# A change to a kernel

A Trainium2 kernel in Tile. Each change is traced through the code before it is run; then its result is given, and at the end why.

## The reference

~~~python
import math
import jax, jax.numpy as jnp
from jax import lax
import numpy as np
D_MODEL = 1024
BATCH = 1
SEQ = 2048
DEPTH = 1
HEAD_DIM = 64
ATTN_WIDTH = D_MODEL // 2
CONV_WIDTH = D_MODEL // 4
POOL_WIDTH = D_MODEL // 4
MIX_WIDTH = ATTN_WIDTH + CONV_WIDTH + POOL_WIDTH
N_Q_HEADS = ATTN_WIDTH // HEAD_DIM
N_KV_HEADS = 2
KV_WIDTH = N_KV_HEADS * HEAD_DIM
CONV_K = 3
POOL_WINDOWS = (2, 4, 8, 16)
POOL_GROUP = POOL_WIDTH // len(POOL_WINDOWS)
IN_WIDTH = ATTN_WIDTH + 2 * KV_WIDTH + 3 * CONV_WIDTH + POOL_WIDTH
D_FF = 4 * D_MODEL
WINDOW = 128
BLOCK = 128
N_BUCKETS = 32
MAX_DISTANCE = 128
EPS = 1e-6
NEG = -1e30
kernel_name = "hymba_style_conv_swa_pool_hybrid"
def rmsnorm(x, g):
    xf = x.astype(jnp.float32)
    y = xf * lax.rsqrt(jnp.mean(xf * xf, axis=-1, keepdims=True) + EPS)
    return (y * g.astype(jnp.float32)).astype(x.dtype)
def t5_causal_bucket(dist):
    n = jnp.maximum(dist, 0)
    max_exact = N_BUCKETS // 2
    nf = jnp.maximum(n, 1).astype(jnp.float32)
    large = max_exact + (jnp.log(nf / max_exact) / math.log(MAX_DISTANCE / max_exact)
                         * (N_BUCKETS - max_exact)).astype(jnp.int32)
    large = jnp.minimum(large, N_BUCKETS - 1)
    return jnp.where(n < max_exact, n, large)
def sliding_window_attention(q, k, v, sinks, rel_bias):
    B, S = q.shape[0], q.shape[1]
    nb = S // BLOCK
    G = N_Q_HEADS // N_KV_HEADS
    qb = q.reshape(B, nb, BLOCK, N_KV_HEADS, G, HEAD_DIM)
    kb = k.reshape(B, nb, BLOCK, N_KV_HEADS, HEAD_DIM)
    vb = v.reshape(B, nb, BLOCK, N_KV_HEADS, HEAD_DIM)
    pad = ((0, 0), (1, 0), (0, 0), (0, 0), (0, 0))
    k_band = jnp.concatenate([jnp.pad(kb, pad)[:, :-1], kb], axis=2)
    v_band = jnp.concatenate([jnp.pad(vb, pad)[:, :-1], vb], axis=2)
    scale = 1.0 / math.sqrt(HEAD_DIM)
    scores = jnp.einsum('bnqhgd,bnkhd->bnhgqk', qb, k_band).astype(jnp.float32) * scale
    qi = jnp.arange(BLOCK, dtype=jnp.int32)[:, None] + BLOCK
    kj = jnp.arange(2 * BLOCK, dtype=jnp.int32)[None, :]
    dist = qi - kj
    bias = rel_bias.astype(jnp.float32)[t5_causal_bucket(dist)]
    bias = jnp.transpose(bias, (2, 0, 1)).reshape(N_KV_HEADS, G, BLOCK, 2 * BLOCK)
    band_ok = (dist >= 0) & (dist < WINDOW)
    kpos = jnp.arange(nb, dtype=jnp.int32)[:, None] * BLOCK - BLOCK + kj
    valid = band_ok[None] & (kpos >= 0)[:, None, :]
    scores = jnp.where(valid[None, :, None, None], scores + bias, NEG)
    sink = sinks.astype(jnp.float32).reshape(1, 1, N_KV_HEADS, G, 1, 1)
    m = jnp.maximum(jnp.max(scores, axis=-1, keepdims=True), sink)
    p = jnp.exp(scores - m)
    denom = jnp.sum(p, axis=-1, keepdims=True) + jnp.exp(sink - m)
    probs = (p / denom).astype(v.dtype)
    out = jnp.einsum('bnhgqk,bnkhd->bnqhgd', probs, v_band)
    return out.reshape(B, S, ATTN_WIDTH)
def short_conv_mixer(b_gate, c_gate, hc, conv_w):
    u = c_gate * hc
    y = lax.conv_general_dilated(
        u, conv_w[:, None, :].astype(u.dtype), window_strides=(1,),
        padding=[(CONV_K - 1, 0)], dimension_numbers=('NWC', 'WIO', 'NWC'),
        feature_group_count=CONV_WIDTH)
    return b_gate * y
def multiscale_pool_mixer(p, pool_w, pool_scale):
    B, S = p.shape[0], p.shape[1]
    pf = p.astype(jnp.float32)
    cs = jnp.pad(jnp.cumsum(pf, axis=1), ((0, 0), (1, 0), (0, 0)))
    t = jnp.arange(S, dtype=jnp.int32)
    means = []
    for gi, w in enumerate(POOL_WINDOWS):
        csg = cs[:, :, gi * POOL_GROUP:(gi + 1) * POOL_GROUP]
        upper = csg[:, 1:]
        lower = jnp.pad(csg, ((0, 0), (w - 1, 0), (0, 0)))[:, :S]
        count = jnp.minimum(t + 1, w).astype(jnp.float32)[None, :, None]
        means.append((upper - lower) / count)
    pooled = jnp.concatenate(means, axis=-1) - pf
    pooled = pooled.reshape(B, S, len(POOL_WINDOWS), POOL_GROUP)
    mixed = jnp.einsum('bsgc,gcd->bsgd', pooled, pool_w.astype(jnp.float32)).reshape(B, S, POOL_WIDTH)
    return (mixed * pool_scale.astype(jnp.float32)).astype(p.dtype)
def setup_inputs(seed: int = 0) -> dict:
    key = jax.random.key(seed)
    ks = jax.random.split(key, 14)
    f32 = jnp.float32
    nrm = lambda k, shape, s: jax.random.normal(k, shape, f32) * s
    return {
        "x": nrm(ks[0], (BATCH, SEQ, D_MODEL), 1.0),
        "norm1": 1.0 + nrm(ks[1], (DEPTH, D_MODEL), 0.02),
        "w_in": nrm(ks[2], (DEPTH, D_MODEL, IN_WIDTH), D_MODEL ** -0.5),
        "conv_w": nrm(ks[3], (DEPTH, CONV_K, CONV_WIDTH), CONV_K ** -0.5),
        "sinks": nrm(ks[4], (DEPTH, N_Q_HEADS), 0.5),
        "pool_w": nrm(ks[5], (DEPTH, len(POOL_WINDOWS), POOL_GROUP, POOL_GROUP), POOL_GROUP ** -0.5),
        "pool_scale": 1.0 + nrm(ks[6], (DEPTH, POOL_WIDTH), 0.02),
        "w_out": nrm(ks[7], (DEPTH, MIX_WIDTH, D_MODEL), MIX_WIDTH ** -0.5),
        "norm2": 1.0 + nrm(ks[8], (DEPTH, D_MODEL), 0.02),
        "w1": nrm(ks[9], (DEPTH, D_MODEL, D_FF), D_MODEL ** -0.5),
        "w2": nrm(ks[10], (DEPTH, D_FF, D_MODEL), D_FF ** -0.5),
        "rel_bias": nrm(ks[11], (N_BUCKETS, N_Q_HEADS), 0.2),
        "final_norm": 1.0 + nrm(ks[12], (D_MODEL,), 0.02),
    }
def reference(x, norm1, w_in, conv_w, sinks, pool_w, pool_scale, w_out, norm2, w1, w2, rel_bias, final_norm):
    splits = np.cumsum([ATTN_WIDTH, KV_WIDTH, KV_WIDTH, CONV_WIDTH, CONV_WIDTH, CONV_WIDTH]).tolist()
    for l in range(DEPTH):
        h = rmsnorm(x, norm1[l])
        proj = h @ w_in[l]
        q, k, v, b_gate, c_gate, hc, p = jnp.split(proj, splits, axis=-1)
        attn_out = sliding_window_attention(q, k, v, sinks[l], rel_bias)
        conv_out = short_conv_mixer(b_gate, c_gate, hc, conv_w[l])
        pool_out = multiscale_pool_mixer(p, pool_w[l], pool_scale[l])
        mixed = jnp.concatenate([attn_out, conv_out, pool_out], axis=-1)
        x = x + mixed @ w_out[l]
        h2 = rmsnorm(x, norm2[l])
        x = x + jnp.square(jax.nn.relu(h2 @ w1[l])) @ w2[l]
    return rmsnorm(x, final_norm)
_drawn_inputs = setup_inputs
def setup_inputs(seed=0):
    import zlib
    import numpy as np
    out = dict(_drawn_inputs(seed))
    spreads = {}
    factors = {'norm1': 3.039,
     'sinks': 64.0,
     'pool_scale': 30.387,
     'norm2': 13.27,
     'rel_bias': 3.468,
     'final_norm': 8.313}
    for name, (base, spread) in spreads.items():
        noise = np.random.default_rng([zlib.crc32(name.encode()), seed]).standard_normal(out[name].shape)
        drawn = base * np.exp(spread * noise) if base else spread * noise
        out[name] = __import__('jax').numpy.asarray(drawn.astype(out[name].dtype))
    for name, factor in factors.items():
        out[name] = (out[name] * factor).astype(out[name].dtype)
    return out
~~~

## The kernel

This version passes the check below. Parts that the changes do not touch are left out, as marked.

~~~python
import math
from contextlib import ExitStack
import numpy as np
import concourse.bass as bass
import concourse.tile as tile
from concourse import mybir
from concourse._compat import with_exitstack
from concourse.masks import make_identity
F32 = mybir.dt.float32
F32R = mybir.dt.float32r
I32 = mybir.dt.int32
AF = mybir.ActivationFunctionType
ALU = mybir.AluOpType
AX = mybir.AxisListType
PSUM = bass.MemoryType.PSUM
DRAM = bass.MemoryType.DRAM
P = 128
D = 1024
KC = D // P
S = 2048
T = 512
NB = S // T
HD = 64
NH = 8
NKV = 2
DFF = 4096
NBUCKET = 32
MAXDIST = 128
WINDOW = 128
EPS = 1e-6
NEG = -1e30
# ... lines 32 to 37 stand in the diff
PIW = 32
PIC = 34
PSK = PIC + 32
NPAR = PSK + NH
IN_ORDER = (4, 0, 1, 5, 2, 3, 12, 13, 8, 10, 6, 9, 11, 7)
# ... lines 43 to 56 stand in the diff
def tile_trunk(
    ctx: ExitStack,
    tc: tile.TileContext,
    xT: bass.AP,
    win: bass.AP,
    wout: bass.AP,
    w1: bass.AP,
    w2: bass.AP,
# ... lines 65 to 68 left out
    outT: bass.AP,
):
    nc = tc.nc
    pe, act, dve, gp, sp = nc.tensor, nc.scalar, nc.vector, nc.gpsimd, nc.sync
    cst = ctx.enter_context(tc.tile_pool(name="cst", bufs=1, side="left"))
    wp = ctx.enter_context(tc.tile_pool(name="wp", bufs=2, side="left"))
    dr = ctx.enter_context(tc.tile_pool(name="dr", bufs=1, space=DRAM))
# ... lines 76 to 169 stand in the diff
        while len(parts) <= min(i + ahead, len(plan) - 1):
            w_split()
        flush()
        return parts[i]
    def flush():
        while late:
            late.pop(0)()
    def mm3(ps, hi, lo, xh, xl, first, last):
        pe.matmul(ps, hi, xh, start=first, stop=False)
        pe.matmul(ps, hi, xl, start=False, stop=False)
        pe.matmul(ps, lo, xh, start=False, stop=last)
    prm = cst.tile([P, NPAR], F32, name="prm")
    ident = cst.tile([P, P], F32, name="ident")
# ... lines 183 to 189 stand in the diff
    pB, sB = opened("pB", bufs=1, side="left")
    ps_mm, s1 = opened("ps_mm", bufs=3, space=PSUM)
    ps_sc, s2 = opened("ps_sc", bufs=1, space=PSUM)
    ps_tr, s3 = opened("ps_tr", bufs=2, space=PSUM)
    ps_av, s4 = opened("ps_av", bufs=1, space=PSUM)
    def tmp(name):
# ... lines 196 to 207 stand in the diff
        dve.tensor_scalar(
            out=y.bitcast(I32), in0=t.bitcast(I32), scalar1=-0.5, scalar2=1597463007.0,
            op0=ALU.mult, op1=ALU.add,
        )
        for it in range(3):
            dve.tensor_tensor(out=t, in0=y, in1=y, op=ALU.mult)
            dve.tensor_tensor(out=t, in0=t, in1=v, op=ALU.mult)
            dve.scalar_tensor_tensor(
                out=(r if it == 2 else y), in0=t, scalar=1.5, in1=y, op0=ALU.add, op1=ALU.mult
            )
    def row_store(r, a, t0, w, psp, tag, name, t):
        n = r.shape[-1]
        ps = psp.tile([P, T], F32, tag=tag, name=f"pr_{name}")
        pe.transpose(ps[:n, :P], r, ident)
        t = t[:n, :P]
        act.copy(t, ps[:n, :P])
        m, rest = w // P, w % P
        row = rows[a][:, t0 : t0 + w]
        def store():
            sp.dma_start(row[:, : m * P].rearrange("o (n u) -> (o n) u", n=m), t[:m])
            if rest:
                sp.dma_start(row[:, m * P :], t[m : m + 1, P - rest :])
        late.append(store)
    def row_load(out, a, t0):
        w = out.shape[-1]
        sp.dma_start(out, rows[a][:, t0 : t0 + w].to_broadcast([P, w]))
    def bcast(r, w, psp, tag, name):
        ps = psp.tile([P, T], F32, tag=tag, name=f"pbc_{name}")[:, :w]
        for j, o in enumerate(starts(w)):
            a = j * P - o
            pe.matmul(ps[:, j * P : o + P], r[:, j : j + 1].to_broadcast([P, P]), ident[:, a:], start=True, stop=True)
        return ps
    xr, xhl, rbs, nacc = {}, {}, {}, {}
    def norm_load(b, k):
        t = pA.tile([P, T], F32, tag="xr", name=f"xr{b}_{k}", bufs=KC)
        sp.dma_start(t, xT[k * P : (k + 1) * P, b * T : (b + 1) * T])
        xr[b, k] = t
    def norm_square(b, k, eng):
        if k == 0:
            nacc[b] = pB.tile([P, T], F32, tag="acc", name=f"acc{b}")
            act.activation(nacc[b], xr[b, k], AF.Square)
            return
        sq = tmp(f"sq{b}_{k}")
        act.activation(sq, xr[b, k], AF.Square)
        eng.tensor_tensor(out=nacc[b], in0=nacc[b], in1=sq, op=ALU.add)
# ... lines 253 to 259 stand in the diff
            act.copy(rbs[b], bcast(nr[b], T, ps_tr, "tr", f"n1_{b}"))
        else:
            row_load(rbs[b], "n1", b * T)
    def norm_apply(b, k):
        if k == 0:
            xhl[b] = (
                pA.tile([P, KC, T], F32R, tag="xh", name=f"xh{b}"), pA.tile([P, KC, T], F32R, tag="xl", name=f"xl{b}")
            )
        xh, xl = xhl[b]
        g = prm[:, PG1 + k : PG1 + k + 1]
        if b == 0:
            act.activation(xh[:, k], xr[b, k], AF.Copy, scale=g)
            dve.scalar_tensor_tensor(
                out=xl[:, k], in0=xr[b, k], scalar=g, in1=f32(xh[:, k]), op0=ALU.mult, op1=ALU.subtract
            )
            return
        hf = tmp(f"hf{b}_{k}")
        dve.scalar_tensor_tensor(out=hf, in0=xr[b, k], scalar=g, in1=rbs[b], op0=ALU.mult, op1=ALU.mult)
        act.copy(xh[:, k], hf)
        dve.tensor_tensor(out=xl[:, k], in0=hf, in1=f32(xh[:, k]), op=ALU.subtract)
    dve.memset(ones, 1.0 / D)
    warm = cst.tile([P, 1], F32, name="warm")
    act.dma_start(prm, par)
    act.activation(warm, ones, AF.Exp)
    for k in range(KC):
# ... lines 285 to 290 stand in the diff
            norm_apply(0, k)
        if k < 6:
            w_split(dve)
        if k >= 2:
            norm_square(0, k - 2, gp)
    bias = pA.tile([P, NH, 2 * P], F32, name="bias")
    def build_bias():
        oh = pA.tile([P, ELEN], F32, tag="pth", name="oh", bufs=3)
        rl = pA.tile([P, NH], F32, name="rl")
        gp.memset(oh, 0.0)
        gp.memset(rl, 1.0)
        sp.dma_start(oh[0 : NBUCKET + 1], oneh)
        sp.dma_start(rl[0:NBUCKET], rel)
        ps = ps_tr.tile([P, T], F32, tag="tr", name="pse")
# ... lines 305 to 323 left out
    VV = pA.tile([P, 5, NKV, P], F32R, name="VV")
# ... lines 325 to 331 left out
    def start_first(tiles):
        ws = [(w_next(0), w_next(0)) for _ in tiles]
        xh, xl = xhl[0]
        pss = [ps_mm.tile([P, T], F32, tag="mm", name=f"pj0_{i}") for i in tiles]
        for step in range(KC + 2 * len(tiles) - 2):
            for n, (w, ps) in enumerate(zip(ws, pss)):
                k = step - 2 * n
                if 0 <= k < KC:
                    hi, lo = w[k // HC]
                    mm3(ps, hi[:, k % HC], lo[:, k % HC], xh[:, k], xl[:, k], k == 0, k == KC - 1)
        first.update(zip(tiles, pss))
    def proj(b, i, mid=None, bank=None):
# ... lines 344 to 346 left out
        else:
            xh, xl = xhl[b]
            ps = ps_mm.tile([P, T], F32, tag="mm", name=f"pj{b}_{i}") if bank is None else bank
            for k in range(KC):
                if k % HC == 0:
                    hi, lo = w_next()
# ... lines 353 to 378 left out
    def do_v(b, ps):
# ... lines 380 to 384 left out
        pt = ps_tr.tile([P, T], F32, tag="tr", name=f"pvt{b}")
# ... lines 386 to 388 left out
        for g in range(NKV):
            hi, lo = VV[:, 1:5, g, g * HD : (g + 1) * HD], VV[:, 1:5, g, (1 - g) * HD : (2 - g) * HD]
# ... lines 391 to 437 left out
            ps = ps_tr.tile([P, T], F32, tag="tr", name=f"pt{b}_{j}_{g}_{kh}")
# ... lines 439 to 452 left out
    def att_out(b, j, g, av, eng):
# ... lines 454 to 458 left out
        hi = mxh[rows, 4:8, j * P : (j + 1) * P]
        lo = mxl[rows, 4:8, j * P : (j + 1) * P]
        act.copy(hi, o)
        eng.tensor_tensor(out=lo, in0=o, in1=f32(hi), op=ALU.subtract)
# ... lines 463 to 469 left out
        (dve if b else gp).tensor_tensor(out=uu[:, i, 2:], in0=ps, in1=ct[i], op=ALU.mult)
# ... lines 471 to 482 left out
        gp.tensor_tensor(out=mxl[:, 2 + i], in0=o, in1=f32(mxh[:, 2 + i]), op=ALU.subtract)
    def do_p(b, i, ps):
# ... lines 485 to 488 left out
        def add(o, src, rows, lo, sh, dst0=0):
            gp.tensor_tensor(
                out=o[rows, lo:], in0=src[rows, lo:], in1=src[rows, lo - sh : 16 + T - sh], op=ALU.add
            )
# ... lines 493 to 520 left out
        gp.tensor_tensor(out=ol, in0=o, in1=f32(oh), op=ALU.subtract)
# ... lines 522 to 524 left out
        ps = ps_tr.tile([P, T], F32, tag="tr", name=f"ppm{b}_{i}")
# ... lines 526 to 531 left out
    acc2 = {}
    def out_proj(b, c):
        xo = pB.tile([P, T], F32, tag="xo", name=f"xo{b}_{c}", bufs=2)
        ps = ps_mm.tile([P, T], F32, tag="mm", name=f"po{b}_{c}")
        for k in range(KC):
            if k % HC == 0:
                hi, lo = w_next()
            if k == 0:
                sp.dma_start(xo, xT[c * P : (c + 1) * P, b * T : (b + 1) * T])
            mm3(ps, hi[:, k % HC], lo[:, k % HC], mxh[:, k], mxl[:, k], k == 0, k == KC - 1)
        dve.tensor_tensor(out=xo, in0=ps, in1=xo, op=ALU.add)
        late.append(lambda: sp.dma_start(x1s[c][:, b * T : (b + 1) * T], xo))
        if c == 0:
            acc2[b] = cst.tile([P, TM], F32, tag="acc2", name=f"acc2_{b}")[:, :T]
            act.activation(acc2[b], xo, AF.Square)
        else:
            sq = tmp(f"sr{b}_{c}")
# ... lines 549 to 596 stand in the diff
    evac = {4: do_k, 5: do_v}
    for i in range(4):
        evac[i] = lambda b, ps, i=i: do_q(b, i, ps)
# ... lines 600 to 605 left out
    for b in range(NB):
        if b == 0:
            start_first(IN_ORDER[:3])
# ... lines 609 to 621 left out
        for n, i in enumerate(IN_ORDER[NPRE:]):
# ... lines 623 to 633 left out
            if 2 <= n < 10:
                att_out(*av, dve if n > 5 else gp)
# ... lines 636 to 639 left out
            elif n == 7:
                do_pool(b, 1)
                do_pmix(b, 0)
            elif n == 9:
                do_pmix(b, 1)
            if 2 <= n < 4 and b + 1 < NB:
                norm_square(b + 1, n - 2, gp)
# ... lines 647 to 652 stand in the diff
                    for k in range(2 + c * 6 // 2, 2 + (c + 1) * 6 // 2):
                        norm_square(b + 1, k, dve)
                elif c == 2:
                    norm_rstd(b + 1)
                elif c == 3:
                    row_store(nr[b + 1], "n1", (b + 1) * T, T, ps_tr, "tr", f"n1_{b + 1}", tmp(f"row1_{b}"))
                elif c == 4:
                    norm_bcast(b + 1)
                else:
                    for k in {5: (0, 1), 6: (2, 3, 4), 7: (5, 6, 7)}[c]:
                        norm_apply(b + 1, k)
            else:
# ... lines 665 to 882 stand in the diff
    oh = np.zeros((NBUCKET + 1, ELEN), np.float32)
    half = NBUCKET // 2
    for n in range(ELEN):
        dist = 2 * P - 1 - n
        if 0 <= dist < WINDOW:
            d = dist
            if dist >= half:
                d = half + int(math.log(dist / half) / math.log(MAXDIST / half) * (NBUCKET - half))
# ... lines 891 to 894 left out
def _params(norm1, norm2, final_norm, conv_w, pool_scale, sinks):
# ... lines 896 to 901 left out
    for i in range(2):
        for a in range(2):
            w = POOL_WINDOWS[2 * i + a]
            rows = slice(64 * a, 64 * a + 64)
# ... lines 906 to 908 left out
def _col_tiles(w):
    r, c = w.shape
    return w.reshape(r // P, P, c // P, P).transpose(2, 1, 0, 3).reshape(c // P, P, r)
_OUT = ("out_0_dram", (D, S), "float32")
def kernel(**inputs):
# ... lines 914 to 920 stand in the diff
    host = {
        "xT": a["x"][0].T,
# ... lines 923 to 929 stand in the diff
        "pw": a["pool_w"][0],
    }
    nc = _bacc.Bacc("TRN2", target_bir_lowering=False, num_devices=1)
    arrays, args = {}, []
    for name, v in host.items():
        v = np.ascontiguousarray(v)
        arrays[f"in_{name}_dram"] = v
        args.append(nc.dram_tensor(f"in_{name}_dram", v.shape, mybir.dt.from_np(v.dtype), kind="ExternalInput").ap())
    args.append(nc.dram_tensor(_OUT[0], _OUT[1], F32, kind="ExternalOutput").ap())
# ... lines 939 to 942 left out
~~~

## The check

Each version is built for the chip and then run in the instruction-level simulator with its race detector on. The run must end, and the outputs must be finite and agree with the reference within bounds. A version can fail by a data race, a semaphore race, a deadlock, NaN or inf, wrong values, a read of memory that it has not written, or a refusal by the build. The simulator fills memory that was never written with NaN and refuses most reads of bytes that still belong to an earlier tile. Tile gives a tile its slot at its first write; tiles of one tag take their slots in the order in which the code first writes them, while other ready work may be reordered; a deadlock over slots is found when the kernel is built. The race detector takes semaphore waits and drains, with what follows from them, as order. Queue order serves between TensorE's matmuls and transposes, except in the row-tile case below; on another engine it does not order a compute instruction's write after an earlier compute instruction's read, whatever the distance. It also counts as data races, when nothing orders them, two engines on one PSUM bank and 32-partition quadrant, reads included; two matmuls from different row tiles of one tiling mode into one bank and quadrant; and two Pool instructions in which different Q7 cores both read or both write the same 16 partitions, the cores being counted from each operand's start partition. A wait on an engine's compute instruction covers its earlier compute instructions. Most reads of SBUF or PSUM bytes last written under another tensor's name are refused, padding included.

## Change 1, to the kernel above

~~~diff
--- before.py
+++ after.py
@@ -32,6 +32,8 @@
 POOL_WINDOWS = (2, 4, 8, 16)
 ELEN = 384
 OPS = ("B11", "B21", "T2", "T3", "T1", "B22", "T4")
+OPS2 = ("B11", "T1", "T3", "T2", "B21", "B22", "T4")
+WITH = {"B11": "A11", "B21": "A12", "T2": "S2", "T3": "S3", "T1": "S1", "B22": "S4", "T4": "A22"}
 PG1, PG2, PGF = 0, 8, 16
 PCW = 24
 PPS = 30
@@ -43,14 +45,13 @@
 HC = KC // 2
 FPC = 4
 FCH = DFF // P // FPC
-PASSES = ((0, 704), (704, 704), (1408, 640))
+PASSES = ((0, 684), (684, 684), (1368, 680))
 TM = max(w for _, w in PASSES)
 TH = TM // 2
-TAIL = 256
-XX = 2
-RENEW = 3
-EARLY = (3, 3, 3)
-SQ = {(0, 1 + k) if k < 6 else (1, k - 6): k for k in range(KC)}
+RING, LEAD = 5, 4
+HID_POOL = ()
+ON_DVE = (1, 4)
+NQ = DFF // P // 2
 def f32(ap):
     return ap.bitcast(F32)
 @with_exitstack
@@ -76,94 +77,101 @@
     def opened(name, **kw):
         st = ExitStack()
         return st.enter_context(tc.tile_pool(name=name, reuse_waits="tile", **kw)), st
-    raw_src, plan, early = [], [], set()
-    def plan_tile(src, halves=(0, 1)):
-        for h in halves:
-            plan.append((len(raw_src), h))
+    raw_src, plan, late = [], [], []
+    def plan_load(src):
         raw_src.append(src)
+        return len(raw_src) - 1
+    def halves(t):
+        return t[:, : HC * P], t[:, HC * P :]
     for b in range(NB):
-        for c in IN_ORDER:
-            plan_tile(win[c])
-        for c in range(KC):
-            plan_tile(wout[c])
-    N1 = len(raw_src)
+        for t in [win[c] for c in IN_ORDER] + [wout[c] for c in range(KC)]:
+            plan += [(plan_load(h), None) for h in halves(t)]
+    N1 = len(plan)
+    ssum = {}
+    def plan_group(p, key, ops, t0, t1):
+        a = dict(zip(("A11", "A12", "A21", "A22"), halves(t0) + halves(t1)))
+        if p == 0:
+            order = [WITH[o] for o in ops]
+            names = ("A11", "A12", "A21", "A22") if order[1] == "A12" else ("A11", "A21", "A22", "A12")
+            at = {n: plan_load(a[n]) for n in names}
+            for o in ops:
+                ssum[key, WITH[o]] = dr.tile([P, HC * P], F32, name=f"ss_{key}_{o}") if WITH[o][0] == "S" else None
+                plan.append((at, (key, WITH[o])))
+        else:
+            for o in ops:
+                n = WITH[o]
+                plan.append((plan_load(a[n] if n[0] == "A" else ssum[key, n]), None))
     for p in range(len(PASSES)):
-        for q in range(FCH * FPC // 2):
-            r = len(raw_src)
-            raw_src += [w1[2 * q], w1[2 * q + 1]]
-            if q < EARLY[p]:
-                early.update(range(len(plan) + 1, len(plan) + 7, 2))
-            plan += [(r, 0), (r, 1), (r, "S2"), (r, "S3"), (r, "S1"), (r, "S4"), (r + 1, 1)]
-            if q >= 2 and q % 2 == 0:
-                for i in range(4):
-                    plan_tile(w2[q // 2 - 1, i])
-        for i in range(4):
-            plan_tile(w2[FCH - 1, i])
+        for c in range(FCH):
+            for q in (2 * c, 2 * c + 1):
+                plan_group(p, f"1_{q}", OPS, w1[2 * q], w1[2 * q + 1])
+            for g in range(2):
+                plan_group(p, f"2_{c}_{g}", OPS2, w2[c, g, 0], w2[c, g, 1])
     last_use = {}
     for j, (r, what) in enumerate(plan):
-        last_use[r] = j
+        if what is None:
+            last_use[r] = j
+        else:
+            key, n = what
+            for m in {"S2": ("A11",), "S1": (), "S3": ("A11", "A21"), "S4": ("A12",)}.get(n, (n,)):
+                last_use[r[m]] = j
     raws, parts, sums = [], [], {}
+    ring = {"raw": [], "raw2": []}
     pY = pH = None
-    RING, LEAD = 6, 4
-    NLAST = 2 * FPC - 2
-    def raw_slot(i):
-        if i < N1 + 2:
-            return "raw", i - 2
-        n = i - N1
-        return ("raw", i - 4) if n % 4 < 2 else ("raw2", i - 4 if n >= 6 else -1)
     def w_load():
         i = len(raws)
         if i == len(raw_src):
             return False
-        tag, before = raw_slot(i)
-        if before >= 0 and last_use[before] >= len(parts) or tag == "raw2" and pY is None:
-            return False
-        pool = wp if tag == "raw" else pY
-        t = pool.tile([P, D], F32, tag=tag, name=f"wr{i}", bufs=2)
-        for a in range(2 if i == 0 else 1):
-            o = slice(a * HC * P, (a + 1) * HC * P) if i == 0 else slice(0, D)
-            sp.dma_start(t[:, o], raw_src[i][:, o])
-        raws.append(t)
-        return True
-    def half(r, h):
-        return raws[r][:, h * HC * P : (h + 1) * HC * P]
-    def w_sum(name, a, b, op):
-        t = pH.tile([P, HC * P], F32, tag="ws", name=f"{name}_{len(parts)}", bufs=3)
+        for tag, n in (("raw", 4), ("raw2", 1)):
+            old = ring[tag]
+            if (tag == "raw" or pY) and (len(old) < n or last_use[old[-n]] < len(parts)):
+                t = (wp if tag == "raw" else pY).tile([P, HC * P], F32, tag=tag, name=f"wr{i}", bufs=n)
+                sp.dma_start(t, raw_src[i])
+                raws.append(t)
+                old.append(i)
+                return True
+        return False
+    def raw(i):
+        while len(raws) <= i:
+            assert w_load()
+        return raws[i]
+    def w_sum(name, a, b, op, out=None):
+        t = pH.tile([P, HC * P], F32, tag="ws", name=f"{name}_{len(parts)}", bufs=2) if out is None else out
         dve.tensor_tensor(out=t, in0=a, in1=b, op=op)
+        sums[name] = t
+    def w_src(r, what):
+        if what is None:
+            return raw(r)
+        key, n = what
+        if n[0] == "A":
+            return raw(r[n])
+        if "S1" not in sums:
+            w_sum("S1", raw(r["A21"]), raw(r["A22"]), ALU.add)
+        if n == "S2":
+            w_sum("S2", sums["S1"], raw(r["A11"]), ALU.subtract)
+        elif n == "S3":
+            w_sum("S3", raw(r["A11"]), raw(r["A21"]), ALU.subtract, raw(r["A21"]))
+        elif n == "S4":
+            w_sum("S4", raw(r["A12"]), sums["S2"], ALU.subtract, raw(r["A12"]))
+        t = sums[n]
+        late.append(lambda: sp.dma_start(ssum[key, n], t))
         return t
-    def w_src(r, what):
-        if what == 0 or what == 1:
-            return half(r, what)
-        if what == "S2":
-            sums["S1"] = w_sum("s1", half(r + 1, 0), half(r + 1, 1), ALU.add)
-            sums["S2"] = w_sum("s2", sums["S1"], half(r, 0), ALU.subtract)
-        elif what == "S3":
-            sums["S3"] = w_sum("s3", half(r, 0), half(r + 1, 0), ALU.subtract)
-        elif what == "S4":
-            return w_sum("s4", half(r, 1), sums["S2"], ALU.subtract)
-        return sums[what]
     def w_split(eng=None):
         j = len(parts)
         r, what = plan[j]
-        while len(raws) <= r + (what in ("S1", "S2", "S3", "S4")):
-            assert w_load()
         src = w_src(r, what).rearrange("p (k c) -> p k c", k=HC)
-        last = len(plan) - j
-        if last > NLAST:
-            hi = wp.tile([P, HC, P], F32R, tag="whi", name=f"wh{j}", bufs=RING)
-            lo = wp.tile([P, HC, P], F32R, tag="wlo", name=f"wl{j}", bufs=RING)
-        else:
-            hi = pH.tile([P, HC, P], F32R, tag=f"hh{OPS[last - 1]}", name=f"wh{j}")
-            lo = pH.tile([P, HC, P], F32R, tag=f"hl{OPS[last - 1]}", name=f"wl{j}")
+        if what and what[1] == WITH["T4"]:
+            sums.clear()
+        hi = wp.tile([P, HC, P], F32R, tag="whi", name=f"wh{j}", bufs=RING)
+        lo = wp.tile([P, HC, P], F32R, tag="wlo", name=f"wl{j}", bufs=RING)
         if eng is None:
-            eng = gp if r < N1 or j in early or raw_src[r].tensor.name == w2.tensor.name else dve
+            eng = gp if j < N1 or j % 7 not in ON_DVE else dve
         act.copy(hi, src)
         eng.tensor_tensor(out=lo, in0=src, in1=f32(hi), op=ALU.subtract)
         parts.append((hi, lo))
-        while len(raws) <= r + 3 and w_load():
+        while w_load():
             pass
     used = [0]
-    late = []
     def w_next(ahead=LEAD):
         i = used[0]
         used[0] += 1
@@ -183,7 +191,10 @@
     ones = cst.tile([P, 1], F32, name="ones")
     rstd2 = cst.tile([P, S // P], F32, name="rstd2")
     x1s = [dr.tile([P, S], F32, name=f"x1s_{k}") for k in range(KC)]
-    x2s = [dr.tile([P, S], F32, name=f"x2s_{k}") for k in range(KC)]
+    x2s = {
+        (p, o): dr.tile([P, HC, TH], F32, name=f"x2s_{p}_{o}") for p in range(1, len(PASSES)) for o in OPS
+    }
+    ysc = [dr.tile([P, S], F32, name=f"ysc_{k}") for k in range(KC)]
     esc = dr.tile([NH, P, ELEN], F32, name="esc")
     rows = {a: dr.tile([1, S], F32, name=f"row_{a}") for a in ("n1", "n2", "n3")}
     pA, sA = opened("pA", bufs=1, side="right")
@@ -196,12 +207,11 @@
         return pB.tile([P, T], F32, tag="tmp", name=name, bufs=4)
     def starts(w):
         return [min(o, w - P) for o in range(0, w, P)]
-    def rstd_of(accs, r, w, psp, tag, name):
+    def rstd_of(acc, r, offs, psp, tag, name):
         n = r.shape[-1]
         ps = psp.tile([P, T], F32, tag=tag, name=f"pst_{name}")
-        for j, o in enumerate(starts(w)):
-            for m, acc in enumerate(accs):
-                pe.matmul(ps[:, j : j + 1], acc[:, o : o + P], ones, start=(m == 0), stop=(m == len(accs) - 1))
+        for j, o in enumerate(offs):
+            pe.matmul(ps[:, j : j + 1], acc[:, o : o + P], ones, start=True, stop=True)
         v, y, t = [cst.tile([P, 6], F32, tag=f"n{a}", name=f"n{a}_{name}", bufs=2)[:, :n] for a in "vyt"]
         dve.tensor_scalar(out=t, in0=ps[:, :n], scalar1=EPS, scalar2=None, op0=ALU.add)
         dve.tensor_scalar(out=v, in0=ps[:, :n], scalar1=EPS, scalar2=-0.5, op0=ALU.add, op1=ALU.mult)
@@ -253,7 +263,7 @@
     nr = {}
     def norm_rstd(b):
         nr[b] = cst.tile([P, 4], F32, tag="nr", name=f"r1_{b}", bufs=2)
-        rstd_of([nacc[b]], nr[b], T, ps_tr, "tr", f"n1_{b}")
+        rstd_of(nacc[b], nr[b], starts(T), ps_tr, "tr", f"n1_{b}")
     def norm_bcast(b):
         rbs[b] = pB.tile([P, T], F32, tag="rb", name=f"rb{b}")
         if b == 0:
@@ -285,6 +295,8 @@
         norm_load(0, k)
         if k in (0, 2, 4):
             w_load()
+            if k < 4:
+                w_load()
     make_identity(nc, ident)
     for k in range(KC + 2):
         if k < KC:
@@ -549,48 +561,47 @@
             act.activation(sq, xo, AF.Square)
             gp.tensor_tensor(out=acc2[b], in0=acc2[b], in1=sq, op=ALU.add)
     rb2, hbs = {}, {}
+    pX = None
     def norm2_rstd(b, psp, tag):
-        rstd_of([acc2[b]], rstd2[:, 4 * b : 4 * b + 4], T, psp, tag, f"n2_{b}")
+        rstd_of(acc2[b], rstd2[:, 4 * b : 4 * b + 4], starts(T), psp, tag, f"n2_{b}")
     def norm2_row(b, psp, tag, t):
         row_store(rstd2[:, 4 * b : 4 * b + 4], "n2", b * T, T, psp, tag, f"n2_{b}", t)
     def norm2_bcast(p):
         t0, w = PASSES[p]
         rb2[p] = pH.tile([P, TM], F32, tag="rb", name=f"rb2_{p}")[:, :w]
         row_load(rb2[p], "n2", t0)
-    hf = {}
-    def norm2_read(p, m, src, name):
-        t0, w = PASSES[p]
-        t = pH.tile([P, TM], F32, tag="xx", name=f"{name}{p}_{m}", bufs=XX)[:, :w]
-        sp.dma_start(t, src[m][:, t0 : t0 + w])
-        return t
     def norm2_scale(p, m, t):
         dve.scalar_tensor_tensor(
             out=t, in0=t, scalar=prm[:, PG2 + m : PG2 + m + 1], in1=rb2[p], op0=ALU.mult, op1=ALU.mult
         )
-    def norm2_write(p, m, t):
+    def norm2_read(p, m, t):
         t0, w = PASSES[p]
-        late.append(lambda: sp.dma_start(x2s[m][:, t0 : t0 + w], t))
-    def norm2_load(p, k):
+        sp.dma_start(t, x1s[m][:, t0 : t0 + w])
+    def norm2_ops(p):
+        w = PASSES[p][1] // 2
+        hbs[p] = {
+            o: [pH.tile([P, HC, TH], F32R, tag=f"h{a}{o}", name=f"h{a}{o}_{p}")[:, :, :w] for a in "hl"] for o in OPS
+        }
+    def sub(out, a, b):
+        dve.tensor_tensor(out=out, in0=a, in1=b, op=ALU.subtract)
+    hf = {}
+    def norm2_first(k):
+        w = PASSES[0][1]
         for m in (k, k + HC):
-            if p:
-                hf[m] = norm2_read(p, m, x2s, "xn")
-            else:
-                hf[m] = norm2_read(p, m, x1s, "xx")
-                norm2_scale(p, m, hf[m])
-    def norm2_split(p, k):
-        w = PASSES[p][1] // 2
+            hf[m] = pX.tile([P, TM], F32, tag="xx", name=f"xx{m}", bufs=2)[:, :w]
+            norm2_read(0, m, hf[m])
+            norm2_scale(0, m, hf[m])
+    def norm2_split(k):
+        w = PASSES[0][1] // 2
         if k == 0:
-            hbs[p] = {
-                o: [pH.tile([P, HC, TH], F32R, tag=f"h{a}{o}", name=f"h{a}{o}_{p}")[:, :, :w] for a in "hl"] for o in OPS
-            }
+            norm2_ops(0)
         a, b = hf[k], hf[k + HC]
         blk = {"B11": a[:, :w], "B12": a[:, w:], "B21": b[:, :w], "B22": b[:, w:]}
         for name, x, y in (("T1", "B12", "B11"), ("T2", "B22", "T1"), ("T3", "B22", "B12"), ("T4", "B21", "T2")):
-            t = pH.tile([P, TH], F32, tag="tt", name=f"{name}_{p}_{k}", bufs=4)[:, :w]
-            dve.tensor_tensor(out=t, in0=blk[x], in1=blk[y], op=ALU.subtract)
-            blk[name] = t
+            blk[name] = pX.tile([P, TH], F32, tag="tt", name=f"{name}_{k}", bufs=4)[:, :w]
+            sub(blk[name], blk[x], blk[y])
         for i, o in enumerate(OPS):
-            hi, lo = hbs[p][o]
+            hi, lo = hbs[0][o]
             act.copy(hi[:, k], blk[o])
             (gp if i % 2 else dve).tensor_tensor(out=lo[:, k], in0=blk[o], in1=f32(hi[:, k]), op=ALU.subtract)
     units = [(j, g) for g in range(NKV) for j in range(4)]
@@ -647,6 +658,7 @@
         if b + 1 == NB:
             sA.close()
             pH, sH = opened("pH", bufs=1, side="right")
+            pX, sX = opened("pX", bufs=1, side="right")
         for c in range(KC):
             if b + 1 < NB:
                 if c < 2:
@@ -665,218 +677,265 @@
                 if c == 0:
                     norm2_bcast(0)
                 if 1 <= c <= HC:
-                    norm2_split(0, c - 1)
+                    norm2_split(c - 1)
                 if c < HC:
-                    norm2_load(0, c)
+                    norm2_first(c)
             out_proj(b, c)
     flush()
-    for st in (sB, s4, s3, s2, s1):
+    for st in (sX, sB, s4, s3, s2, s1):
         st.close()
     pY, sY = opened("pY", bufs=1, side="left")
     psb, t1 = opened("psb", bufs=4, space=PSUM)
     psc, t2 = opened("psc", bufs=2, space=PSUM)
     def um(name, w):
         return pY.tile([P, TH], F32, tag="u", name=name, bufs=8)[:, :w]
-    hid = {}
-    def prod(ws, hb, w, name):
-        ps = psb.tile([P, T], F32, tag="b", name=name)[:, :w]
-        for k in range(HC):
-            mm3(ps, ws[0][:, k], ws[1][:, k], hb[0][:, k], hb[1][:, k], k == 0, k == HC - 1)
-        return ps
-    def mlp1(p, q, hook=lambda i: None):
+    def vm(name, w=TM):
+        return pY.tile([P, TM], F32, tag="v", name=name, bufs=2)[:, :w]
+    def add(out, a, b, eng=dve):
+        eng.tensor_tensor(out=out, in0=b, in1=a, op=ALU.add)
+    def prod(ps, ws, blocks, hb):
+        for n, (k, m) in enumerate(blocks):
+            mm3(ps, ws[0][:, k], ws[1][:, k], hb[0][:, m], hb[1][:, m], n == 0, n == len(blocks) - 1)
+    hops = {}
+    def mlp1(p, q, hook):
         w = PASSES[p][1] // 2
-        hb = hbs[p]
-        th, tl = [
-            [pY.tile([P, TM], F32R, tag=f"t{a}", name=f"t{a}{p}_{q}_{f}", bufs=5) for f in range(2)] for a in "hl"
-        ]
-        hid[q] = (th, tl)
-        halves = slice(0, w), slice(w, 2 * w)
-        def add(out, a, ps):
-            dve.tensor_tensor(out=out, in0=ps, in1=a, op=ALU.add)
-        def hidden(c, f, n):
-            act.activation(c, c, AF.Relu)
-            act.activation(c, c, AF.Square)
-            hi, lo = th[f][:, halves[n]], tl[f][:, halves[n]]
-            act.copy(hi, c)
-            dve.tensor_tensor(out=lo, in0=c, in1=f32(hi), op=ALU.subtract)
-        ps = {o: None for o in OPS}
-        c11, u2, u3, c22 = [um(f"{a}_{p}_{q}", w) for a in ("c11", "u2", "u3", "c22")]
+        c, m = divmod(q, 2)
+        if m == 0:
+            hops[c] = {
+                o: [pY.tile([P, 2, TH], F32R, tag=f"o{a}{o}", name=f"o{a}{o}_{p}_{c}")[:, :, :w] for a in "hl"]
+                for o in OPS
+            }
+        def act2(t):
+            act.activation(t, t, AF.Relu)
+            act.activation(t, t, AF.Square)
+        def op(o, t):
+            hi, lo = hops[c][o]
+            act.copy(hi[:, m], t)
+            (gp if o in HID_POOL else dve).tensor_tensor(out=lo[:, m], in0=t, in1=f32(hi[:, m]), op=ALU.subtract)
+        ps = {}
+        c11, c12, c21, c22 = [um(f"{a}_{p}_{q}", w) for a in ("c11", "c12", "c21", "c22")]
         for i, o in enumerate(OPS):
-            b = ps[o] = prod(w_next(), hb[o], w, f"b{o}_{p}_{q}")
+            b = ps[o] = psb.tile([P, T], F32, tag="b", name=f"b{o}_{p}_{q}")[:, :w]
+            prod(b, w_next(), [(k, k) for k in range(HC)], hbs[p][o])
             if o == "B11":
                 act.copy(c11, b)
-            elif o == "B21":
-                pass
             elif o == "T2":
-                add(u2, c11, b)
+                add(c12, c11, b)
                 add(c11, c11, ps["B21"])
-                hidden(c11, 0, 0)
+                act2(c11)
+                op("B11", c11)
             elif o == "T3":
-                add(u3, u2, b)
+                add(c21, c12, b)
             elif o == "T1":
-                add(u2, u2, b)
-                add(c22, u3, b)
-                hidden(c22, 1, 1)
+                add(c12, c12, b)
+                add(c22, c21, b)
+                act2(c22)
+                op("B22", c22)
             elif o == "B22":
-                add(u2, u2, b)
-                hidden(u2, 0, 1)
-            else:
-                add(u3, u3, b)
-                hidden(u3, 1, 0)
+                add(c12, c12, b)
+                act2(c12)
+                sub(c11, c12, c11)
+                op("T1", c11)
+                sub(c12, c22, c12)
+                op("T3", c12)
+                sub(c22, c22, c11)
+                op("T2", c22)
+            elif o == "T4":
+                add(c21, c21, b)
+                act2(c21)
+                op("B21", c21)
+                sub(c21, c21, c22)
+                op("T4", c21)
             hook(i)
-    def mlp2(p, c, y, after=lambda k: None, ws=None, toks=None):
+    ys = {}
+    def y_tiles(p):
+        w = PASSES[p][1] // 2
+        for j in range(HC):
+            for o in OPS:
+                ys[p, j, o] = pY.tile([P, TH], F32, tag=f"y{o}{j}", name=f"y{o}_{p}_{j}")[:, :w]
+    def y_load(p, j):
+        t0, w = PASSES[p]
+        h = w // 2
+        for o, k, a in (("B21", 2 * j, 0), ("B22", 2 * j, h), ("T4", 2 * j + 1, 0), ("T3", 2 * j + 1, h)):
+            sp.dma_start(ys[p, j, o], x1s[k][:, t0 + a : t0 + a + h])
+    def y_fix(p, j):
+        sub(ys[p, j, "T4"], ys[p, j, "T4"], ys[p, j, "T3"])
+    def y_end(p, j, o, done):
+        y = {n: ys[p, j, n] for n in OPS}
+        if o == "T2":
+            add(y["T2"], y["B11"], y["T2"])
+            add(y["T3"], y["T2"], y["T3"])
+            add(y["T2"], y["T2"], y["T1"])
+            add(y["T1"], y["T3"], y["T1"])
+            done(2 * j + 1, 1, y["T1"])
+        elif o == "B21":
+            add(y["B21"], y["B11"], y["B21"])
+            done(2 * j, 0, y["B21"])
+        elif o == "B22":
+            add(y["B22"], y["T2"], y["B22"])
+            done(2 * j, 1, y["B22"])
+        elif o == "T4":
+            add(y["T4"], y["T3"], y["T4"])
+            done(2 * j + 1, 0, y["T4"])
+    def mlp2(p, c, done, after=lambda n: None):
+        w = PASSES[p][1] // 2
+        for g in range(2):
+            for i, o in enumerate(OPS2):
+                ws = w_next()
+                for n in range(2):
+                    j = 2 * g + n
+                    y = ys[p, j, o]
+                    ps = psc.tile([P, T], F32, tag=f"c{n}", name=f"o{p}_{c}_{j}_{o}")[:, :w]
+                    prod(ps, ws, [(2 * n + m, m) for m in range(2)], hops[c][o])
+                    if c == 0 and o in ("B11", "T1", "T2"):
+                        act.copy(y, ps)
+                    else:
+                        add(y, y, ps)
+                    if c == FCH - 1:
+                        y_end(p, j, o, done)
+                after(7 * g + i)
+    def norm2_blocks(p, k, step, t={}):
         w = PASSES[p][1]
-        for k in range(KC):
-            hi, lo = w_next() if ws is None else ws[k]
-            for n, o in enumerate([slice(0, w // 2), slice(w // 2, w)] if toks is None else [toks]):
-                ps = psc.tile([P, T], F32, tag=f"c{n if toks is None else k % 2}", name=f"o{p}_{c}_{k}_{n}")
-                ps = ps[:, : o.stop - o.start]
-                for f in range(FPC):
-                    th, tl = hid[2 * c + f // 2]
-                    mm3(ps, hi[:, f], lo[:, f], th[f % 2][:, o], tl[f % 2][:, o], f == 0, f == FPC - 1)
-                dve.tensor_tensor(out=y[k][:, o], in0=ps, in1=y[k][:, o], op=ALU.add)
-            after(k)
+        h = w // 2
+        def put(o, x):
+            late.append(lambda: sp.dma_start(x2s[p, o][:, k, :h], x))
+        if step == 0:
+            for m in (0, 1):
+                t[m] = vm(f"xx{p}_{k}_{m}", w)
+                norm2_read(p, k + m * HC, t[m])
+            return
+        b11, b12, b21, b22 = [t[m][:, a : a + h] for m in (0, 1) for a in (0, h)]
+        if step == 1:
+            for m in (0, 1):
+                norm2_scale(p, k + m * HC, t[m])
+            put("B11", b11)
+            put("B21", b21)
+            put("B22", b22)
+        else:
+            sub(b11, b12, b11)
+            put("T1", b11)
+            sub(b12, b22, b12)
+            put("T3", b12)
+            sub(b22, b22, b11)
+            put("T2", b22)
+            sub(b21, b21, b22)
+            put("T4", b21)
+    def norm2_take(p, o):
+        w = PASSES[p][1] // 2
+        if o == OPS[0]:
+            norm2_ops(p)
+        hi, lo = hbs[p][o]
+        t = vm(f"xv{p}_{o}", 2 * w).rearrange("p (k t) -> p k t", k=2)
+        sp.dma_start(t, x2s[p, o][:, 0:2, :w])
+        act.copy(hi[:, 0:2], t)
+        gp.tensor_tensor(out=lo[:, 0:2], in0=t, in1=f32(hi[:, 0:2]), op=ALU.subtract)
+        for k in (2, 3):
+            t = um(f"xu{p}_{o}_{k}", w)
+            sp.dma_start(t, x2s[p, o][:, k, :w])
+            act.copy(hi[:, k], t)
+            sub(lo[:, k], t, f32(hi[:, k]))
     acc3, r3, rb3 = {}, {}, {}
-    def pieces(w):
-        n = -(-w // TH)
-        return [slice(i * w // n, (i + 1) * w // n) for i in range(n)]
-    def final_square(t0, w, k, yk, eng=gp):
+    def final_acc(p):
+        acc3[p] = cst.tile([P, TM], F32, tag="acc2", name=f"acc3_{p}")[:, : PASSES[p][1]]
+    def final_read(p, k):
+        t0, w = PASSES[p]
+        t = vm(f"yf{p}_{k}", w)
+        sp.dma_start(t, ysc[k][:, t0 : t0 + w])
+        return t
+    def final_square(p, k, t):
         if k == 0:
-            acc3[t0] = [cst.tile([P, TM], F32, tag="acc2", name=f"acc3_{t0}")[:, :w]]
-        for i, o in enumerate(pieces(w)):
-            a = acc3[t0][0][:, o]
-            if k == 0:
-                act.activation(a, yk[:, o], AF.Square)
-                continue
-            sq = um(f"sf{t0}_{k}_{i}", o.stop - o.start)
-            act.activation(sq, yk[:, o], AF.Square)
-            eng.tensor_tensor(out=a, in0=a, in1=sq, op=ALU.add)
-    def final_rstd(t0, w):
-        r3[t0] = cst.tile([P, 6], F32, tag="nr3", name=f"r3_{t0}", bufs=2)[:, : len(starts(w))]
-        rstd_of(acc3[t0], r3[t0], w, psb, "b", f"n3_{t0}")
-    def final_row(t0, w):
-        row_store(r3[t0], "n3", t0, w, psb, "b", f"n3_{t0}", um(f"row3_{t0}", P))
-    def final_load(t0, w):
-        rb3[t0] = pH.tile([P, TM], F32, tag="rb", name=f"rb3_{t0}")[:, :w]
-        row_load(rb3[t0], "n3", t0)
-    def final_bcast(t0, w):
-        rb3[t0] = bcast(r3[t0], w, psb, "b", f"n3_{t0}")
-    def final_store(t0, k, o, t, eng):
-        eng.dma_start(outT[k * P : (k + 1) * P, t0 + o.start : t0 + o.stop], t)
-    def final_apply(t0, w, k, yk):
-        for i, o in enumerate(pieces(w)):
-            t = um(f"of{t0}_{k}_{i}", o.stop - o.start)
-            dve.scalar_tensor_tensor(
-                out=t, in0=yk[:, o], scalar=prm[:, PGF + k : PGF + k + 1], in1=rb3[t0][:, o],
-                op0=ALU.mult, op1=ALU.mult,
-            )
-            late.append(lambda o=o, t=t: final_store(t0, k, o, t, sp))
-    def y_load(p, k):
+            final_acc(p)
+            act.activation(acc3[p], t, AF.Square)
+        else:
+            act.activation(t, t, AF.Square)
+            add(acc3[p], acc3[p], t, gp)
+    def final_rstd(p, offs):
+        r3[p] = cst.tile([P, 6], F32, tag="nr3", name=f"r3_{p}", bufs=2)[:, : len(offs)]
+        rstd_of(acc3[p], r3[p], offs, psb, "b", f"n3_{p}")
+    def final_row(p):
         t0, w = PASSES[p]
-        t = pY.tile([P, TM], F32, tag=f"y{k}", name=f"y{p}_{k}")[:, :w]
-        sp.dma_start(t, x1s[k][:, t0 : t0 + w])
-        return t
-    NQ = FCH * FPC // 2
-    ys = {}
-    def renew(p, k):
-        final_apply(*PASSES[p - 1], k, ys[p - 1][k])
-        late.append(lambda: ys[p].append(y_load(p, k)))
+        row_store(r3[p], "n3", t0, w, psb, "b", f"n3_{p}", vm(f"row3_{p}"))
+    def final_load(p):
+        t0, w = PASSES[p]
+        rb3[p] = pH.tile([P, TM], F32, tag="rb", name=f"rb3_{p}")[:, :w]
+        row_load(rb3[p], "n3", t0)
+    def final_mul(k, t, rb):
+        dve.scalar_tensor_tensor(
+            out=t, in0=t, scalar=prm[:, PGF + k : PGF + k + 1], in1=rb, op0=ALU.mult, op1=ALU.mult
+        )
+    def final_store(k, t0, t):
+        late.append(lambda: sp.dma_start(outT[k * P : (k + 1) * P, t0 : t0 + t.shape[-1]], t))
+    def final_apply(p, k, t):
+        final_mul(k, t, rb3[p])
+        final_store(k, PASSES[p][0], t)
+    def side_work(p):
+        ev = {}
+        def on(q, i, f, *a):
+            ev.setdefault((q + i // 7, i % 7), []).append(lambda: f(*a))
+        for j in range(HC):
+            on(0, 3 + 2 * j, y_load, p, j)
+            on(1, 5, y_fix, p, j)
+        if p == 0:
+            on(0, 2, norm2_rstd, NB - 1, psc, "c0")
+            on(1, 6, lambda: norm2_row(NB - 1, psc, "c0", vm("row2")))
+        else:
+            d, ts = p - 1, {}
+            def read(k):
+                ts[k] = final_read(d, k)
+            for k in range(KC):
+                q, i = 1 + k // 2, 3 * (k % 2)
+                on(q, i, read, k)
+                on(q, i + 2, lambda k=k: final_square(d, k, ts[k]))
+                on(q + 5, i, read, k)
+                on(q + 5, i + 2, lambda k=k: final_apply(d, k, ts[k]))
+            on(5, 0, lambda: final_rstd(d, starts(PASSES[d][1])))
+            on(5, 3, final_row, d)
+            on(5, 6, final_load, d)
+        if p + 1 < len(PASSES):
+            on(10, 0, norm2_bcast, p + 1)
+            for k in range(HC):
+                on(10 + k, 1, norm2_blocks, p + 1, k, 0)
+                on(10 + k, 3, norm2_blocks, p + 1, k, 1)
+                on(10 + k, 6, norm2_blocks, p + 1, k, 2)
+        return ev
     for p, (t0, w) in enumerate(PASSES):
         lastp = p == len(PASSES) - 1
-        ys.setdefault(p, [])
-        ahead = {}
-        def hook(i, p=p, lastp=lastp):
-            at = q, i
-            if p == 0:
-                if at == (0, 3):
-                    norm2_rstd(NB - 1, psc, "c0")
-                elif 1 <= q < 3:
-                    if len(ys[0]) < KC:
-                        ys[0].append(y_load(0, len(ys[0])))
-                if at == (1, 6):
-                    norm2_row(NB - 1, psc, "c0", um("row2", P))
+        y_tiles(p)
+        ev = side_work(p)
+        def hook(i):
+            for f in ev.get((q, i), ()):
+                f()
+        def done(k, n, t):
+            h = PASSES[p][1] // 2
+            if lastp:
+                a = acc3[p][:, n * h : (n + 1) * h]
+                if (k, n) in ((1, 1), (0, 0)):
+                    act.activation(a, t, AF.Square)
+                else:
+                    sq = um(f"sq_{k}_{n}", h)
+                    act.activation(sq, t, AF.Square)
+                    add(a, a, sq, dve if k > 3 else gp)
             else:
-                done = PASSES[p - 1]
-                k = SQ.get(at)
-                if k is not None:
-                    final_square(*done, k, ys[p - 1][k])
-                elif at == (1, 6):
-                    final_rstd(*done)
-                elif at == (2, 1):
-                    final_row(*done)
-                elif at == (2, 4):
-                    final_load(*done)
-            if not lastp:
-                if at == (4, 0):
-                    norm2_bcast(p + 1)
-                elif 5 <= q < 5 + KC:
-                    m = q - 5
-                    if i == 0:
-                        ahead[m] = norm2_read(p + 1, m, x1s, "xx")
-                    elif i == 4:
-                        norm2_scale(p + 1, m, ahead[m])
-                        norm2_write(p + 1, m, ahead[m])
+                a = t0 + n * h
+                late.append(lambda: sp.dma_start(ysc[k][:, a : a + h], t))
         for q in range(NQ):
             mlp1(p, q, hook)
-            if q >= 2 and q % 2 == 0:
-                if p and q == 2:
-                    for k in range(RENEW):
-                        renew(p, k)
-                    mlp2(p, 0, ys[p], lambda k: renew(p, k + RENEW) if k + RENEW < KC else None)
-                else:
-                    mlp2(p, q // 2 - 1, ys[p])
-        if not lastp:
-            def after(k):
-                if k % 2 == 1:
-                    norm2_load(p + 1, k // 2 + 1) if k < 7 else None
-                else:
-                    norm2_split(p + 1, k // 2)
-            norm2_load(p + 1, 0)
-            mlp2(p, FCH - 1, ys[p], after)
-    ws = [w_next(0) for _ in range(KC)]
-    h = w - TAIL
-    def on_pool(m):
-        return m > 1
-    def after_first(k):
-        yk = ys[p][k][:, :h]
-        final_square(t0, h, k, yk, gp if k < 3 else dve)
-        if on_pool(k):
-            act.activation(yk, yk, AF.Copy, scale=prm[:, PGF + k : PGF + k + 1])
-    mlp2(p, FCH - 1, ys[p], after_first, ws, slice(0, h))
-    def final_mul(t, w, k, yk, pool=False):
-        if pool:
-            gp.tensor_tensor(out=yk, in0=yk, in1=rb3[t], op=ALU.mult)
-        else:
-            dve.scalar_tensor_tensor(
-                out=yk, in0=yk, scalar=prm[:, PGF + k : PGF + k + 1], in1=rb3[t], op0=ALU.mult, op1=ALU.mult
-            )
-        late.append(lambda: final_store(t, k, slice(0, w), yk, sp))
-    def after_last(k):
-        final_square(t0 + h, TAIL, k, ys[p][k][:, h:], gp if k < 4 else dve)
-        if k == 0:
-            final_rstd(t0, h)
-        elif k == 1:
-            final_bcast(t0, h)
-            rb = pH.tile([P, TM], F32, tag="rb", name="rb3")[:, :h]
-            act.copy(rb, rb3[t0])
-            rb3[t0] = rb
-        m = {2: 2, 2+1: 4, 2+2: 6, 2+3: 8}.get(k, 0)
-        for m in range(max(m - 2, 0), m):
-            final_mul(t0, h, m, ys[p][m][:, :h], on_pool(m))
-        flush()
-    mlp2(p, FCH - 1, ys[p], after_last, ws, slice(h, w))
+            if q == NQ - 1 and lastp:
+                final_acc(p)
+            if q % 2:
+                take = q == NQ - 1 and not lastp
+                mlp2(p, q // 2, done, lambda n: norm2_take(p + 1, OPS[n // 2]) if take and n % 2 == 0 else None)
     flush()
-    final_rstd(t0 + h, TAIL)
-    final_bcast(t0 + h, TAIL)
-    for k in range(KC):
-        if k % 2 == 0:
-            o = (wp, pY)[k // 2 % 2].tile([P, D], F32, tag=("raw", "raw2")[k // 2 % 2], name=f"out_{k}", bufs=2)[:, : 2 * TAIL].rearrange("p (c t) -> p c t", c=2)
-        dve.scalar_tensor_tensor(
-            out=o[:, k % 2], in0=ys[p][k][:, h:], scalar=prm[:, PGF + k : PGF + k + 1], in1=rb3[t0 + h],
-            op0=ALU.mult, op1=ALU.mult,
-        )
-        if k % 2:
-            sp.dma_start(outT[(k - 1) * P : (k + 1) * P, t0 + h : t0 + w].rearrange("(c p) t -> p c t", c=2), o)
+    h = w // 2
+    offs = starts(h)
+    final_rstd(p, offs + [h + o for o in offs])
+    for n in range(2):
+        rb = bcast(r3[p][:, n * len(offs) : (n + 1) * len(offs)], h, psb, "b", f"n3_{n}")
+        for k in range(KC):
+            t = ys[p, k // 2, (("B21", "B22"), ("T4", "T1"))[k % 2][n]]
+            final_mul(k, t, rb)
+            final_store(k, t0 + n * h, t)
+            flush()
     for st in (t2, t1, sY, sH):
         st.close()
 def _one_hot():
@@ -914,7 +973,7 @@
     import concourse.bacc as _bacc
     from concourse.bass_utils import run_bass_kernel_spmd as _run
     a = {k: np.asarray(v) for k, v in inputs.items()}
-    w2 = a["w2"][0].reshape(FCH, FPC, P, 4, 2, P).transpose(0, 3, 2, 4, 1, 5)
+    w2 = a["w2"][0].reshape(FCH, 2, 2, P, 2, 2, 2, P).transpose(0, 4, 6, 3, 2, 5, 1, 7)
     wo = a["w_out"][0]
     heads = wo[: NH * HD].reshape(NKV, NH // NKV, HD, D).transpose(1, 0, 2, 3).reshape(-1, D)
     wo = np.concatenate([wo[NH * HD + 2 * P :], wo[NH * HD : NH * HD + 2 * P], heads])
@@ -923,7 +982,7 @@
         "win": _col_tiles(a["w_in"][0]),
         "wout": _col_tiles(wo),
         "w1": _col_tiles(a["w1"][0]),
-        "w2": w2.reshape(FCH, 4, P, D),
+        "w2": w2.reshape(FCH, 2, 2, P, D),
         "par": _params(a["norm1"], a["norm2"], a["final_norm"], a["conv_w"], a["pool_scale"], a["sinks"]),
         "rel": a["rel_bias"],
         "oneh": _one_hot(),
~~~

### Trace

1. Hunks in order.
- Constants: `OPS2`, `WITH`, `PASSES` 684/684/680 (TM 684, TH 342), `RING, LEAD = 5, 4`, `ON_DVE`.
- Weight plan: half-tile raw loads, tags `raw` (4) and `raw2` (1), `ws` down to 2, sums written to DRAM `ssum`.
- `x2s` is keyed by pass and operand; `ysc` is new; `rstd_of` takes one accumulator and offsets.
- Start: up to two `w_load` per turn. Norm2: `pX` holds `xx` and `tt`.
- MLP: `hops`, `ys`, `x2s` traffic, `side_work`, new tail. Closing order has `sX` first.
- Host: `w2` relaid to `(FCH, 2, 2, P, D)`.

2. Space in the MLP phase, padding each tile to 32 B.
- cst: prm 74·4 = 296→320, ident 512, ones 32, warm 32, rstd2 64, n-tags 192, nr 64, nr3 64, acc2 2752. Sum 4032.
- wp: raw 8192, whi 10240, wlo 10240. Sum 28672.
- pH: rb 2752, ws 4096, 14 operands of 4·342·4 = 5472, giving 76608. Sum 83456.
- pY: raw2 2048, u 8·1376 = 11008, v 5504, 14 hops of 2752 = 38528, 28 y of 1376 = 38528. Sum 95616.
- Total 211776. The Trainium skill gives about 208 KiB usable, so about 1,000 bytes remain, unless a left-out line adds another constant.
- The earlier phase swaps pY for pB and pX; wp plus pH plus pX plus cst is about 127 KB, below the old 136 KB in the same place. PSUM: psb 4 + psc 2 tags · 2 = 8 banks. It fits, narrowly.

3. Does `start_first` fit five slots? It calls `w_next(0)` six times before any matmul, and `whi` has 5 buffers. Part 5 takes the slot of part 0. Part 0 feeds k = 0..3 of tile 0, at steps 0..3; part 5 feeds k = 4..7 of tile 2, at steps 8..11. Steps 0..3 need only parts 0 and 2 and `xh` for k ≤ 3, written by `norm_apply(0, k)` before the sixth `w_split`. So part 0 is released without part 5, and PE meets no blocked matmul before that. A stall, not a cycle. In steady state parts i..i+4 are live, five of them, and part i's matmuls are traced before `w_next` makes part i+5.

4. Can `assert w_load()` fail? Parts 0..175 use one raw each, so at len(parts) = 176 raws 176..179 are loaded: the four blocks of group 0. Last uses: A11 179, A12 181, A21 179, A22 182.
- After part 179, raw 180 takes A11's slot; the FIFO then stops on A12. pY is still None, and nothing more is needed.
- After part 180, pY is open and raw 181 goes to raw2. After 181, raws 182 and 183 load; after 182, raw 184.
- Group 1 (parts 183..189) has 180..183 present. At part 186 raws 185 and 186 load, at 188 raw 187 goes to raw2.
- At any group start all older raws are dead, so five slots hold the next four. In passes 1 and 2 each part uses one raw. The assertion holds. The start calls: five `w_load`, the fifth returns False harmlessly.

5. In-place sums: `w_sum("S3", ..., raw(r["A21"]))` and S4 into A12. S1 is formed from A21 before S3 in both orders: OPS makes it at T2, OPS2 at T1. A12's own split comes at position 1 or 4, S4 at 5. A11's last use is S3 in OPS and S2 in OPS2; the loop overwrites `last_use` with the later one. `ws` has 2 buffers for S1 and S2, and `sums.clear()` at A22 ends the group.

6. Suspicion: `late.append(lambda: sp.dma_start(ssum[key, n], t))` is flushed only after `while w_load()`. At part 181 raw 183's load is written in the code before S4's store, yet it needs A12's slot, which S4 still occupies. The old tile's release depends on all its accessors, the store included, and the slot is given at the load's first write. The load is not ready until then; the store depends only on the DVE subtract, and ready work may pass it. The tag's own first-write order is untouched because the store writes DRAM. No cycle follows, provided the sync queue's order is the scheduler's to choose, which the stated rules allow.

7. `ssum` reads: every S of pass 0 is stored before `w_load` reaches pass 1's copy, 48 further groups or close to that for most; the last group's copies are read at the end of pass 1. The names `ss_1_q_o` and `ss_2_c_g_o` are unique. All 512 columns are written.

8. Algebra, first product. With T4 = B21−T2: C11 = P(B11)+P(B21), U2 = P(B11)+P(T2), U3 = U2+P(T3), C22 = U3+P(T1), C12 = U2+P(T1)+P(B22), C21 = U3+P(T4). `mlp1` forms exactly these. It then derives c11 = C12−C11 (T1), c12 = C22−C12 (T3), c22 = C22−T1 (T2), c21−c22 (T4), each after `op` has copied the block it overwrites. At `T2`, `add(c12, c11, b)` precedes the overwriting of c11. Right.

9. `w2`: axes (c, m, half, p, g, n, row, col) transpose to (c, g, row, p, half, n, m, col). A half tile has block index 2n+m, as `(2 * n + m, m)` uses it. Operand m comes from q = 2c+m; its first row tile is hidden tile 2q = 4c+2m, half 0. Output tile is 4g+2n+row = 2j+row. Consistent.

10. `ys`: residuals go in B21 (tile 2j, left), B22 (2j, right), T3 (2j+1, right), T4 (2j+1, left, minus T3 by `y_fix`). C22 = U3+P(T1) carries the right residual; C21 = U3+T4 cancels it. Loads occur at (0,3), (0,5), (1,0), (1,2), fix at (1,5), before mlp2 of c = 0. B11, T1, T2 are first written by `act.copy` there. In `y_end` T2 follows B11, T1, T3 in OPS2. Right.

11. `norm2_blocks`: k = 0..3 at q = 10..13. B11's store is appended at i = 3 and flushed by the next `w_next`, before i = 6 overwrites it. All seven operands of each k reach `x2s` over columns :h; `norm2_take` reads :w, the same h (342, then 340). It runs at n = 0, 2, .., 12, seven operands. `norm2_ops` reuses the h tags only after mlp1 q = 15.

12. Shared slots: rb is row data 3 from (5,6) to (9,5), then norm2 at (10,0). acc2 of block 3 ends at (0,2); acc3 of pass 0 starts in pass 1; the last `final_acc` follows (5,0). v users are at most two live, in code order.

13. Pass finals: `starts(684)` gives 6 offsets, last 556; rest 44 comes from columns 84..127, correct. Last pass: first squares are (1,1) for the right half and (0,0) for the left, each written before any add. The tail's offsets 0, 128, 212 and +340 end at 680. Output tiles B21/B22 and T4/T1 match step 10. `final_mul` has one PSUM input on VectorE, within the Trainium skill's limit of one. Pool adds touch SBUF only.

14. Closures: `late` lambdas capture function parameters or locals of each call; `hook` reads q and ev while current. Widths 342 and 340 stay inside one bank, which the Trainium skill bounds at 512 fp32.

15. No fault was found. The riskiest access is the raw load into a slot whose sum store comes later in code; the release that depends on every accessor closes it. The next risk is the space total, about 1,000 bytes below the limit. The forecast is a pass.

Verdict before the run: it passes the check (chance of passing: 77 in 100).

### Result

The version passed the check.

## Why change 1 passed

A near version produced NaN or inf:

~~~text
NonfiniteError: ysc_5_222 has 43776 nan elements, 50%
~~~

From that version to this one:

~~~diff
--- before.py
+++ after.py
@@ -917,5 +917,6 @@
                     add(a, a, sq, dve if k > 3 else gp)
             else:
-                late.append(lambda: sp.dma_start(ysc[k][:, t0 + n * h : t0 + (n + 1) * h], t))
+                a = t0 + n * h
+                late.append(lambda: sp.dma_start(ysc[k][:, a : a + h], t))
         for q in range(NQ):
             mlp1(p, q, hook)
~~~

The place that could break most easily is the store queued in `done`. `late.append` holds the lambda until the next `flush`, which `w_next` runs.

At the end of a pass the last stores are the two `T4` blocks of `g = 1`, tiles 5 and 7, `n = 0`. The next `w_next` belongs to `mlp1` of the following pass, and by then `for p, (t0, w)` has rebound `t0`. `a = t0 + n * h` fixes the column when `done` is called. Its `h`, `k` and `t` are locals or parameters of that call.

The near version computed `t0 + n * h` inside the lambda. Pass 0's late stores then went to column 684 rather than 0, so columns 0 to 341 of those tiles stayed unwritten. `final_read` takes 684 columns × 128 partitions = 87552 elements; the missing half is 342 × 128 = 43776, the 50% of the message, and `ysc_5` is the tile 2·2 + 1.

The deciding rule is Python's late binding of a loop variable, which comes from the code; the message confirms it.

On a chip. No chip run of this version is shown, and a pass in the simulator leaves that open.

The trace in hindsight. The forecast was right. Step 14 covers the decisive line: "`late` lambdas capture function parameters or locals of each call" holds, but it neither names `a` nor tests `t0` across a pass boundary.

Two steps have false words. Step 7, "48 further groups": a pass has 8·(2 + 2) = 32 groups. Step 8, "each after `op` has copied the block it overwrites": C12 in `c12` is never passed to `op`, since no operand is C12 itself; T1 and T3 are only formed from it.

Step 6 rested on the scheduler letting S4's store precede the load written before it, and step 2 on unseen constants. The pass settles that this build found room and no slot deadlock.

To carry over. When a change queues DMA stores in closures flushed later, check each captured loop variable against the first flush after the loop advances, especially for the last items of a pass; bind the address when queuing.
